# A change to a kernel

A Trainium2 kernel in raw Bass. Each change is traced through the code before it is run; then its result is given, and at the end why.

## The inputs

From the reference program:

~~~python
D_MODEL = 1024
BATCH = 1
SEQ = 512
DEPTH = 1
CTX_LEN = 256
GRID_W = 64
D_MIX = D_MODEL
D_CONV = D_MIX // 2
D_RWKV = D_MIX - D_CONV
RWKV_HEAD = 64
RWKV_HEADS = D_RWKV // RWKV_HEAD
W_LORA = 64
A_LORA = 64
G_LORA = 128
N_DIR = 2
D_FF = ((8 * D_MODEL // 3 + 127) // 128) * 128
PROJ = 3 * D_CONV + 3 * D_RWKV + W_LORA + A_LORA + G_LORA
RMS_EPS = 1e-6
GN_EPS = 64e-5
DECAY_SCALE = math.exp(-0.5)
MIX_WIDTH = D_MODEL
HG_HEADS = 4
HG_DK = 128
HG_DV = 128
HG_KEY_WIDTH = HG_HEADS * HG_DK
HG_VAL_WIDTH = HG_HEADS * HG_DV
HG_CHUNK = 64
ATT_HEADS = 8
ATT_KV_HEADS = 2
ATT_GROUP = ATT_HEADS // ATT_KV_HEADS
ATT_HD = 64
ATT_Q_WIDTH = ATT_HEADS * ATT_HD
ATT_KV_WIDTH = ATT_KV_HEADS * ATT_HD
WINDOW = 128
ATT_BLOCK = 128
HG_COLS = 2 * HG_KEY_WIDTH + 2 * HG_VAL_WIDTH
ATT_COLS = ATT_Q_WIDTH + 2 * ATT_KV_WIDTH
IN_COLS = HG_COLS + ATT_COLS
D_FF_2 = 2816
CONV_W = 3
EPS = 1e-6
_drawn_inputs = setup_inputs
def setup_inputs(seed=0):
    out = dict(first_inputs(seed))
    for name, value in second_inputs(seed + 1).items():
        if name != "x":
            out[name + "_2"] = value
    return out
def setup_inputs(seed=0):
    import zlib
    import numpy as np
    out = dict(_drawn_inputs(seed))
    spreads = {}
    factors = {'ctx': 3.706,
     'c_ctx': 8.0,
     'rw_w_up': 3.573,
     'rw_k_k': 8.0,
     'rw_k_a': 5.677,
     'rw_ln_g': 3.886,
     'rw_ln_b': 8.0,
     'ffn_conv_b': 8.0,
     'b_attn_2': 3.978,
     'hg_norm_w_2': 5.973,
     'sinks_2': 8.0,
     'norm_ffn_w_2': 3.902,
     'conv_b_2': 5.795,
     'final_norm_w_2': 2.865}
    for name, (base, spread) in spreads.items():
        noise = np.random.default_rng([zlib.crc32(name.encode()), seed]).standard_normal(out[name].shape)
        drawn = base * np.exp(spread * noise) if base else spread * noise
        out[name] = __import__('jax').numpy.asarray(drawn.astype(out[name].dtype))
    for name, factor in factors.items():
        out[name] = (out[name] * factor).astype(out[name].dtype)
    return out
~~~

## The kernel

This version passes the check below. Parts that the changes do not touch are left out, as marked.

~~~python
from contextlib import ExitStack
import numpy as np
import concourse.bass as bass
from concourse import mybir
F32 = mybir.dt.float32
F32R = mybir.dt.float32r
U32 = mybir.dt.uint32
ALU = mybir.AluOpType
ACT = mybir.ActivationFunctionType
AX = mybir.AxisListType
P = 128
D = 1024
KB = D // P
TX = 512
TC = 256
# ... lines 16 to 29 left out
LEVELS = 6
HC = 128
NH = 4
NB = TX // HC
NQ = 8
HLEV = 7
VEC = {}
_n = 0
for _name, _w in (("n1", KB), ("n2", KB), ("fin", KB), ("cs", 2 * KB), ("adab", 6 * KB), ("conva", 3 * 4),
                  ("wa0", 2 * 8), ("kk", 4), ("ka", 4), ("rk", 4), ("lng", 4), ("lnb", 4), ("fcw", FB * 10),
                  ("nmix", KB), ("nffn", KB), ("batt", 6), ("lb", 8), ("hgn", 1), ("sinks", NQ),
                  ("cw2", FB * 4), ("fin2", KB)):
    VEC[_name] = (_n, _w)
    _n += _w
# ... lines 44 to 55 stand in the diff
    def put(name, a):
        o, w = CON[name]
        c[:, o:o + w] = a.reshape(P, w)
    def both(a):
        return np.concatenate([a, a])
    put("ident", np.eye(P))
    put("ones", np.ones((P, P)))
# ... lines 63 to 68 stand in the diff
        late = 1 - d
        per = []
        for l in range(2, LEVELS + 1):
            m = (t >> l == s >> l) & (t >> (l - 1) & 1 == late)
            per.append(m[:, (np.arange(L) >> (l - 1) & 1) == d])
        maskw.append(np.stack(per, 1))
        partner = (t == (s ^ 1))
        masky1.append(partner[:, (np.arange(L) & 1) == late])
        before, upto = (t < s, t <= s) if d == 0 else (t > s, t >= s)
        masknr.append(np.concatenate([np.where(before, -1.0, 0.0), upto], 1))
        maskkr.append(np.concatenate([before, upto], 1))
    for name, a in (("maskw", maskw), ("masky1", masky1), ("masknr", masknr), ("maskkr", maskkr)):
        put(name, both(np.stack(a, 1)))
    reset = np.ones((NJ, L))
    reset[:, 0] = 0
    put("reset", np.broadcast_to(reset, (P, NJ, L)))
    t, s = np.arange(HC)[:, None], np.arange(HC)[None, :]
    level = np.stack([(t >> l == s >> l) & (t >> (l - 1) & 1 == 1) & (s >> (l - 1) & 1 == 0)
                      for l in range(1, HLEV + 1)])
    c[:, NCON:] = level.transpose(2, 0, 1).reshape(P, NLEVEL)
    return c
def band_masks():
    q, k = np.arange(HC)[:, None], np.arange(2 * HC)[None, :]
    band = (q + HC - k >= 0) & (q + HC - k < HC)
    m = np.stack([band & (k >= HC), band, band, band])
    return np.ascontiguousarray(np.where(m, 0.0, -3e38).transpose(1, 0, 2).astype(np.float32))
RING = 2
STAGES = (("ADA1", 8, 1), ("W_IN", 8, 2), ("W_INB", 1, 3), ("W_INC", 4, 4), ("ADA2", 16, 1), ("W_OUT", 4, 2),
          ("UP1", FB, 2), ("DOWN1", 16, 1), ("W_IN2", 11, 2), ("W_OUT2", 4, 2), ("UP2", FB, 2), ("DOWN2", 16, 1))
SLOT, DONE = {}, []
_n = _g = 0
for _name, _slots, _per in STAGES:
    SLOT[_name] = _g
# ... lines 102 to 108 left out
for _name, _slots, _per in STAGES:
    PIECE[_name] = _n
    for _ in range(_slots):
        if _name not in WHOLE:
            _n += 1 if _name.startswith("DOWN") else 2
            FREED.append(("w_lo", _n))
        else:
            FREED.append(("product", DONE[len(FREED)]))
# ... lines 117 to 127 left out
def two_blocks(nc, xT, ctxT, vec, con, band, w8, w11, lora, gup, outT):
    with ExitStack() as ctx:
# ... lines 130 to 132 left out
        def sem(*names):
            for name in names:
                s[name] = ctx.enter_context(nc.semaphore(name))
        banks = [ctx.enter_context(nc.psum_tensor(f"bank{b}", [P, 512], F32)) for b in range(8)]
        x = sb("x", [P, KB, TX])
        v = sb("v", [P, NVEC])
        k_ = sb("k_", [P, NCON])
        ring = sb("ring", [P, RING, 2 * KB * P])
        mod = sb("mod", [P, 6 * KB, 2])
        gains = sb("gains", [P, 3, KB])
        siluc = sb("siluc", [P, KB, 32])
# ... lines 144 to 174 left out
        w_in = pieces("w_in", *(at_s + KB * (TX + TC) + 2 * KB * P * c for c in range(2)))
# ... lines 176 to 183 left out
        w_of = {"W_IN": w_in, "W_INB": w_in, "W_INC": w_in, "W_OUT": w_out, "UP1": w_up, "W_IN2": w_in2,
# ... lines 185 to 203 left out
            return a.rearrange(f"p ({names}) -> p {names}", **{f"d{i}": n for i, n in enumerate(shape)})
        def kcol(name, *shape):
            o, w = CON[name]
            a = k_[:, o:o + w]
            if not shape:
                return a
            names = " ".join(f"d{i}" for i in range(len(shape)))
            return a.rearrange(f"p ({names}) -> p {names}", **{f"d{i}": n for i, n in enumerate(shape)})
        def spread(a, *shape):
# ... lines 213 to 218 stand in the diff
        reset = kcol("reset")
        level = k_[:, AT_LEVEL:AT_LEVEL + NLEVEL].rearrange("p (l t) -> p l t", l=HLEV)
        A1 = Area()
        kv = A1.take(9, TT)
        px = A1.take(17, TX)
        kk = A1.take(4, TT)
        y_conv, rT, g_lo = px[:, 0:4], px[:, 12:16], px[:, 16]
        y_sum, bonus = px[:, 4:8], px[:, 8:12]
        kT, vT, lowT = kv[:, 0:4], kv[:, 4:8], kv[:, 8]
# ... lines 228 to 231 left out
        ada_w = [Area(staged + 6144 + 2 * KB * P * g) for g in range(7)] + [Area(0)]
        ada_w = [a.take(2, KB, P) for a in ada_w]
        ada_row = Area(2 * KB * P).take(4, 4 * P)
# ... lines 235 to 289 left out
        q_ch = A6.take(NH, HC)
        v_st = A6.take(2, HC)
        vz = A6.take(2, 2, HC)
        pp = A6.take(NQ, 2 * HC)
        pT = A6.take(2 * NQ, HC)
        assert A6.at == at_mix
        mix = A6.take(KB, TX)
        lbv, oml = A6.take(4), A6.take(4)
# ... lines 298 to 304 stand in the diff
        sem("silu_pad", "head_sq", "head_sum", "head_rec", "head_root", "low_tanh", "conv_ready", "presets", "rkr",
            "z_mm", "gate", "pre_mm", "pre_out")
        sem("y_mean", "y_centred", "y_root_mm", "g_sig", "gate_mm", "mixed")
        per_scan = ("cum", "pe", "einv", "kt", "rt", "bh", "kd", "kh", "nr_mm", "nr", "kr_mm", "kr", "tok_mm", "tok",
                    "gu_mm", "gu", "ds_mm", "S", "y_mm", "y_out", "nx_mm", "w", "dx_mm", "X", "Y1", "Y")
        for d in range(2):
            sem(*(f"{n}{d}" for n in per_scan))
        sem("pads_clean", "gate_in", "conv", "silu", "val_free")
        sem("masks_in", "lb", "forget", "q_hg", "cum_f", "cum_scan", "f", "keys_hg", "g_silu", "pads2")
        sem("h_in", "h_d", "h_e", "h_z", "h_mm", "h_s", "h_ec", "h_qe", "h_ke", "h_ke_e", "h_kend", "h_v_mm",
            "h_v", "h_k_mm", "h_k", "h_o_mm", "h_o", "h_ds", "h_S")
        sem("a_in", "a_s_mm", "a_nm", "a_ds", "a_p", "a_es", "a_pn", "a_v_mm", "a_v", "a_t_mm", "a_t",
            "a_o_mm", "a_o")
        sem("mix2", "out")
        sem("dve_step", "act_step", "pool_step")
        class Steps:
            def __init__(self, eng, name):
                self.eng, self.sem, self.n, self.per, self.i = eng, s[name], 0, 0, 0
            def do(self, ins):
                ins.then_inc(self.sem, 1)
                self.n += 1
            def last(self):
                self.eng.wait_ge(self.sem, self.n + self.per * self.i)
# ... lines 328 to 335 left out
        def slot_ready(eng, g, i):
            eng.wait_ge(s[f"slot_in{g % 2}"], 16 * ((g - FIRST) // 2) + 16 + 16 * i)
# ... lines 338 to 346 left out
        bank = [banks[0:4], banks[4:8]]
        def four(b, at, w, of=None):
            return b[:, at:at + NJ * (of or w)].rearrange("p (j t) -> p j t", j=NJ)[:, :, 0:w]
        FIRST = SLOT["W_IN"]
# ... lines 351 to 353 left out
        def _(sp):
            def load(g, i, src, at, used):
                if used is not None:
                    sp.wait_ge(s[used[0]], used[1])
                if src is w8:
                    to = ring[:, g % 2, :].rearrange("p (c n) -> p c n", c=2)
                    ap = w8[bass.ds(2 * at + 4 * i, 2)].rearrange("c p n -> p c n")
                else:
# ... lines 362 to 371 stand in the diff
                        for u in range(2):
                            by, n0 = FREED[g + u]
                            step = FREED[g + u + 2][1] - n0
                            load(g + u, i, src, at + u, (by, n0 - step + step * i))
                if n > 2 and n % 2:
                    load(g, n // 2, src, at, FREED[g + n - 3])
            sp.dma_start(v[:, :], vec).then_inc(s["vec_in"], 16)
            def load_ada(first, n, name):
# ... lines 380 to 393 stand in the diff
            load_stage("W_INB", w8, 16)
            load_stage("W_INC", w8, 17)
            load_stage("ADA2", w8, 21)
            load_stage("W_OUT", w8, 37)
            load_stage("UP1", w8, 41)
            load_stage("DOWN1", w11, 0)
            load_stage("W_IN2", w8, 63)
            sp.wait_ge(s["normed"], 6 * KB)
            sp.dma_start(band_sb, band).then_inc(s["masks_in"], 16)
            sp.dma_start(k_[:, AT_LEVEL:AT_LEVEL + NLEVEL], con[:, NCON:]).then_inc(s["masks_in"], 16)
            load_stage("W_OUT2", w8, 74)
            load_stage("UP2", w8, 78)
            load_stage("DOWN2", w11, 16)
            for k in range(0, KB, 2):
                sp.wait_ge(s["normed"], 8 * KB + k + 2)
                sp.dma_start(outT[:, k:k + 2], x[:, k:k + 2, :]).then_inc(s["out"], 16)
            sp.wait_ge(s["out"], 16 * KB // 2)
        @block.tensor
# ... lines 412 to 432 stand in the diff
                    pe.wait_ge(s["squares"], norms[0] * KB + k + 1)
                    last = mm(bank[:, 0:t], ones, sq[:, k, :], start=k == 0, stop=k == KB - 1)
                last.then_inc(s["square_sum"], 1)
                norms[0] += 1
            def of_block(a, k):
                return a[k // 4][:, k % 4, :] if isinstance(a, list) else a[:, k, :]
            def split_product(out, w, n, hi, lo, k0, first, last, when=None):
                for k in range(n):
                    if when is not None:
                        pe.wait_ge(s[when[0]], when[1] + k + 1)
                    for m, (a, b) in enumerate(((0, lo), (1, hi), (0, hi))):
                        ins = mm(out, w[:, a, k, :], of_block(b, k0 + k),
                                 start=first and k == 0 and m == 0, stop=last and k == n - 1 and m == 2)
                ins.then_inc(s["product"], 1)
# ... lines 447 to 470 left out
            def head_sums():
                pe.wait_ge(s["head_sq"], NJ)
                pe.wait_ge(s["taken"], 27)
                for j in range(NJ):
                    for b in range(TT // P):
                        last = mm(banks[7][:, 8 * b + 2 * j:8 * b + 2 * j + 2], kk_sq[:, j, P * b:P * b + P], headpair,
# ... lines 477 to 498 left out
                        pe.wait_ge(s["w_lo"], 4 * i + n0 + 2 * m + half + 1)
                        split_product(banks[m][:, :], w_down[half], HALF, act_hi, act_lo, HALF * half,
                                      half == 0, half == 1, ("act_lo", used + HALF * half) if start else None)
                tile(0, 0)
                tile(0, 1)
                with pe.Fori(1, KB // 2) as i:
                    tile(i, 0)
                    tile(i, 1)
# ... lines 507 to 513 stand in the diff
            stage("W_INB", [(0, hx, TX), (1, hx, TX), (1, hc_, TC)], 16)
            pe.wait_ge(s["taken"], 19)
            stage("W_INC", [(0, hx, TX), (0, hc_, TC), (1, hx, TX), (1, hc_, TC)], 19, before_last=head_sums)
            def done(name, d, count):
                if count > 0:
                    pe.wait_ge(s[f"{name}{d}"], count)
            def tiles(out, lhs, rhs):
                for j in range(NJ):
                    for r in HALVES:
                        last = mm(out(j, r), lhs(j, r), rhs(j, r), start=True, stop=True)
                return last
            def kk_spread(j):
                if j:
                    pe.wait_ge(s["pre_out"], j)
                for b in range(TT // P):
                    out = banks[7][:, P * b:P * b + P] if b < 2 else banks[6][:, P * (b - 2):P * (b - 2) + P]
                    for e, r in enumerate(HALVES):
                        last = mm(out[r], stat[:, b, 2 * j + e:2 * j + e + 1].broadcast_to([P, HD]), ident, start=True,
                                  stop=True)
                last.then_inc(s["pre_mm"], 1)
            def gate_terms(i):
# ... lines 535 to 538 left out
                for k, (out, r) in enumerate(((w, HALVES[0]), (a, HALVES[1]))):
                    mm(out[:, :], up[r, d, k, j, :], lowT[r, TC:TT], start=True, stop=True)
                for k in range(2):
                    last = mm(c[:, TC * k:TC * k + TC], up[:, d, k, j, :], lowT[:, 0:TC], start=True, stop=True)
                last.then_inc(s["z_mm"], 1)
            def values_turned(i):
                pe.wait_ge(s["pre_out"], NJ + max(i - 1, 0))
                for c in range(2):
                    last = tiles(lambda j, r: banks[6 + i % 2][r, 4 * L * c + L * j:4 * L * c + L * j + L],
                                 lambda j, r: vT[r, j, L * (2 * i + c):L * (2 * i + c) + L], lambda j, r: ident[r, r])
                last.then_inc(s["pre_mm"], 1)
            def bonus_sum(j):
                pe.wait_ge(s["pre_out"], NJ + NC // 2 + j - 1)
                mm(banks[6 + j % 2][:, :], headones, rkr[:, j, :], start=True, stop=True).then_inc(s["pre_mm"], 1)
            pe.wait_ge(s["taken"], TAKEN_IN)
            pe.wait_ge(s["head_root"], 1)
            pe.wait_ge(s["lora_in"], 32)
# ... lines 556 to 574 left out
            pe.wait_ge(s["gate"], 2 * NJ)
            pe.wait_ge(s["pre_out"], 2 * NJ + NC // 2)
            pe.wait_ge(s["presets"], 8)
            def scores_b(q, d):
                sc, isx = scans[d], q >= NCC
                done("kt", d, q + 1)
                done("bh", d, q + 1)
                if isx:
                    done("rt", d, q - NCC + 1)
# ... lines 584 to 590 stand in the diff
            def scores_k(q, d):
                sc = scans[d]
                done("kh", d, q + 1)
                done("tok", d, q)
                n = 2 * L if q >= NCC else L
                tiles(lambda j, r: bank[d][1][r, 2 * L * j:2 * L * j + n], lambda j, r: sc.kh[r, j, :],
                      lambda j, r: sc.ktrt[r, q % 3, j, 0:n]).then_inc(s[f"kr_mm{d}"], 1)
            def turned(m, d):
                sc = scans[d]
                done("kr", d, m + 1)
                for k, src in enumerate((sc.bh, sc.kh)):
                    last = tiles(lambda j, r: bank[d][1][r, NJ * L * k + L * j:NJ * L * k + L * j + L],
                                 lambda j, r: src[r, j, :], lambda j, r: ident[r, r])
                last.then_inc(s[f"tok_mm{d}"], 1)
            def state_in(n, d):
# ... lines 606 to 609 left out
                for j in range(NJ):
                    out = bank[d][3][:, L * j:L * j + L]
                    for r in HALVES:
                        mm(out[r], sc.ktrt[r, n % 3, j, 0:L], sc.S[r, n % 2, j, :], start=True, stop=False)
                    for r in HALVES:
                        last = mm(out[r], sc.kr[r, n % 2, j, 0:L], v_in[r, j, :], start=False, stop=True)
# ... lines 616 to 622 left out
            def state_terms(n, d):
# ... lines 624 to 626 left out
                v_in = v_tok[:, place(d, n) // L]
                for j in range(NJ):
                    out = bank[d][3][:, L * j:L * j + L]
                    for r in HALVES:
                        mm(out[r], sc.tok[r, 0, j, :], sc.gu[r, j, :], start=True, stop=False)
                    for r in HALVES:
                        last = mm(out[r], sc.tok[r, 1, j, :], v_in[r, j, :], start=False, stop=True)
                last.then_inc(s[f"ds_mm{d}"], 1)
            def results(n, d):
# ... lines 636 to 642 stand in the diff
                    for r in HALVES:
                        mm(out[r], sc.S[r, n % 2, j, :], sc.ktrt[r, n % 3, j, L:2 * L], start=True, stop=False)
                    for r in HALVES:
                        mm(out[r], v_in[r, j, :], sc.kr[r, n % 2, j, L:2 * L], start=False, stop=False)
                    for r in HALVES:
                        last = mm(out[r], sc.gu[r, j, :], sc.nr[r, n % 2, j, L:2 * L], start=False, stop=True)
                last.then_inc(s[f"y_mm{d}"], 1)
            def nx(m, d, l):
                sc = scans[d]
# ... lines 652 to 657 left out
            def dx(m, d, l):
# ... lines 659 to 665 left out
                if l < LEVELS:
# ... lines 667 to 672 left out
            def ada_parts(n):
                done("nr", 0, n + 2)
                for u in range(2):
                    g = SLOT["ADA2"] + 2 * (n + 1) + u
                    slot_ready(pe, g, 0)
                    w = slot_view(g)
                    for k in range(KB // 2):
                        for q in range(4):
                            b = KB * (q // 2) + 4 * (q % 2) + k
                            last = mm(banks[0][32 * q:32 * q + 32, P * u:P * u + P], siluc[:, 4 * (q % 2) + k, :],
                                      w[:, b, :], start=k == 0, stop=k == KB // 2 - 1,
# ... lines 684 to 690 stand in the diff
                        last = mm(banks[4][:, 4 * u + 2 * c:4 * u + 2 * c + 2], ada_row2[:, u, :], select[:, c, :],
                                  start=True, stop=True)
                last.then_inc(s["ada_turned"], 1)
            both = (0, 1)
            for n in range(-2, NC):
                m, q = n + 1, n + 2
                inv, prep, ada = 0 <= m < NC, q < NC, -1 <= n < 7
                if n >= 0:
                    for d in both:
# ... lines 700 to 754 left out
            for j in range(NJ):
                mm(banks[j][:, :], headones, y_sum[:, j, :], start=True, stop=True).then_inc(s["y_mean"], 1)
            for j in range(NJ):
                mm(banks[4 + j][:, :], gup_sb[:, j * P:(j + 1) * P], g_lo, start=True,
                   stop=True).then_inc(s["gate_mm"], 1)
            for j in range(NJ):
                pe.wait_ge(s["head_sq"], NJ + j + 1)
                for b in range(4):
                    last = mm(banks[0][:, 8 * b + 2 * j:8 * b + 2 * j + 2], ysq[:, j, P * b:P * b + P], headpair,
# ... lines 764 to 766 left out
            for j in range(NJ):
                for b in range(4):
                    for e, r in enumerate(HALVES):
                        last = mm(banks[j][r, P * b:P * b + P], yst[:, b, j, e:e + 1].broadcast_to([P, HD]), ident,
# ... lines 771 to 781 left out
            def mixer2(i):
# ... lines 783 to 788 left out
                for j in range(4):
                    for g in range(2):
                        last = mm(banks[4 + j][:, 256 * g:256 * g + 256], q_ch[:, j, :],
# ... lines 792 to 796 left out
                for hd in range(NH):
                    last = nc.tensor.transpose(heads(banks[2])[:, hd, :], v_ch[:, hd, :], ident)
                last.then_inc(s["h_v_mm"], 1)
                for l in range(1, HLEV + 2):
# ... lines 801 to 805 left out
                    for hd in range(NH):
                        zl = zz[l % 2].rearrange("p (h t) -> p h t", h=NH)
                        if l <= HLEV:
                            last = mm(heads(b)[:, hd, :], zl[:, hd, :], zl[:, hd, :], start=True, stop=True)
                        else:
                            last = mm(heads(b)[:, hd, :], k_ch[:, hd, :], q2d(i, hd), start=True, stop=True)
# ... lines 812 to 814 left out
                for hd in range(NH):
                    last = nc.tensor.transpose(heads(banks[2])[:, hd, :], ke[:, hd, :], ident)
# ... lines 817 to 821 left out
                for hd in range(NH):
                    mm(heads(banks[3])[:, hd, :], v_tok2[:, hd, :], sT[:, hd, :], start=True, stop=False)
                    last = mm(heads(banks[3])[:, hd, :], S2[:, hd, :], qe[:, hd, :], start=False, stop=True)
                last.then_inc(s["h_o_mm"], 1)
                pe.wait_ge(s["a_pn"], i + 1)
                for b in range(4):
                    for c in range(4):
                        last = nc.tensor.transpose(heads(banks[4 + b])[:, c, :],
                                                   pp[:, 2 * b + c // 2, HC * (c % 2):HC * (c % 2) + HC], ident)
# ... lines 831 to 833 left out
                for hd in range(NH):
                    last = mm(heads(banks[3])[:, hd, :], k_tok2[:, hd, :], v_tok2[:, hd, :], start=True, stop=True)
# ... lines 836 to 838 left out
                for c in range(2):
                    last = nc.tensor.transpose(banks[4][:, HC * c:HC * c + HC], v_st[:, c, :], ident)
                last.then_inc(s["a_v_mm"], 1)
                pe.wait_ge(s["a_v"], 2 * i + 2)
                for j in range(4):
                    for n, (g, c) in enumerate(((0, 0), (0, 1), (1, 0), (1, 1))):
                        last = mm(heads(banks[5])[:, j, :], vz[:, g, c, :], pT[:, 4 * j + 2 * g + c, :],
# ... lines 846 to 855 left out
            for hd in range(NH):
                pe.wait_ge(s["head_sq"], 2 * NJ + hd + 1)
                mm(banks[hd][:, :], ones, sq2[:, hd, :], start=True, stop=True).then_inc(s["head_sum"], 1)
# ... lines 859 to 865 left out
        def _(se):
            act_f = nc.scalar.activation
            steps = Steps(se, "act_step")
            se.wait_ge(s["vec_in"], 16)
            se.wait_ge(s["silu_pad"], 1)
            act_f(siluc[:, :, 0:2], vcol("cs", KB, 2), ACT.Silu).then_inc(s["silu_c"], 1)
            def squares(src, to, after=None):
                for k in range(KB):
                    if after:
                        se.wait_ge(s[after[0]], after[1] + k + 1)
                    act_f(to[:, k, :], src[:, k, :], ACT.Square).then_inc(s["squares"], 1)
# ... lines 877 to 881 left out
            def high(w, g, blocks, at, used, i, step):
                slot_ready(se, g, i)
                se.wait_ge(s["product"], used + step * i)
                act_f(w[:, 0], slot_view(g)[:, at:at + blocks, :], ACT.Copy).then_inc(s["w_hi"], 1)
            def split_up(name, i, u, c):
                p0 = DONE[SLOT[name] - 1]
                used = p0 if isinstance(i, int) and i == 0 and u == 0 else p0 + 2 * u - 2 + c + 1
                high(w_of[name][c], SLOT[name] + u, KB, c * KB, used, i, 4)
            def split_down(name, i, m, half):
# ... lines 891 to 894 left out
                if not (start and half == 0):
                    se.wait_ge(s["product"], p0 if start else p0 + 2 * m + half - 1 + 4 * i)
                act_f(w_down[half][:, 0], slot_view(g, HALF), ACT.Copy).then_inc(s["w_hi"], 1)
            def split_first(name):
                for c in range(2):
                    split_up(name, 0, 0, c)
# ... lines 901 to 909 left out
            def split_input(to, src, ready, count):
                for k, (a, b) in enumerate(zip(to, src)):
                    se.wait_ge(s[ready], count + k + 1)
                    act_f(a, b, ACT.Copy).then_inc(s["h_hi"], 1)
            def split_normed(shift, to=hf_hi, src=hf):
                for k in range(KB):
                    se.wait_ge(s["h_f"], split_n[0] + k + 1)
                    bias = 0.0 if shift is None else shift[:, k:k + 1]
                    act_f(to[:, k, :], src[:, k, :], ACT.Copy if shift is None else ACT.Identity,
                          bias=bias).then_inc(s["h_hi"], 1)
                split_n[0] += KB
            se.wait_ge(s["ctx_in"], 16)
# ... lines 922 to 933 stand in the diff
                se.wait_ge(s["product"], product)
                act_f(to, bank, ACT.Copy, **kw).then_inc(s["taken"], 1)
            p_in = DONE[SLOT["W_IN"] - 1]
            def next_high(name, i, u, c, used, step):
                g = SLOT[name] + u + 1
                high(w_of[name][c], g, KB, c * KB, used, i, step)
            def take_x(i, u):
                for c in range(2):
                    m = 4 * i + 2 * u + c
                    next_high("W_IN", i, u, c, p_in + 2 * u + c + 1, 4)
# ... lines 944 to 986 left out
            def done(name, d, count):
                if count > 0:
                    se.wait_ge(s[f"{name}{d}"], count)
            def update_in(n, d, k):
                done("gu_mm", d, 2 * n + k + 1)
                act_f(scans[d].gu, four(bank[d][3], NJ * L * k, L), ACT.Copy,
# ... lines 993 to 1005 left out
            def tok_out(m, d):
                done("tok_mm", d, m + 1)
                done("ds_mm", d, m)
                act_f(scans[d].tok.rearrange("p k j f -> p (k j f)"), bank[d][1][:, :], ACT.Copy).then_inc(s[f"tok{d}"], 1)
            def first_result(n, d):
                done("y_mm", d, n - NCC + 1)
                at = place(d, n) - TC
                act_f(y_sum[:, :, at:at + L], four(bank[d][0], 0, L), ACT.Copy).then_inc(s[f"y_out{d}"], 1)
            def scores_out(q, d):
                done("nr_mm", d, q + 1)
                act_f(scans[d].nr[:, q % 2, :, 0:L], four(bank[d][0], 0, L, 2 * L), ACT.Copy,
                      scale=-1.0).then_inc(s[f"nr{d}"], 1)
            se.wait_ge(s["presets"], 8)
            for n in range(-2, NC):
# ... lines 1020 to 1026 left out
                if -1 <= n < 7:
                    se.wait_ge(s["product"], DONE[SLOT["ADA2"] + 2 * (n + 1) + 1])
                    act_f(ada_row2.rearrange("p u t -> p (u t)"), banks[0][:, 0:2 * P], ACT.Copy).then_inc(s["ada_row"], 1)
# ... lines 1030 to 1040 left out
            se.dma_start(x[:, :, :], xT).then_inc(s["x_in"], 16)
            for j in range(4):
                act_f(ycv[0][:, j, :], y_conv[:, j, :], ACT.Copy).then_inc(s["h_hi"], 1)
# ... lines 1044 to 1048 left out
            split_first("W_OUT")
            split_input([yrw[0][:, j, :] for j in range(NJ)], [y_rwkv[:, j, :] for j in range(NJ)], "mixed", 0)
            squares_split("W_OUT", 35)
            split_first("UP1")
            root(rstd[:, :])
            split_normed(mod[:, 3 * KB:4 * KB, 0])
            def ffn(first, up, down, taken, name):
# ... lines 1056 to 1059 left out
                def body(i, u, last=False):
# ... lines 1061 to 1063 left out
                    se.wait_ge(s["product"], p0 + 4 * i + 2 * u + 1)
                    if name == 1:
                        act_f(pad[u][:, 1:1 + GRID_H, 1:1 + GRID_W],
                              banks[2 * u][:, :].rearrange("p (y x) -> p y x", y=GRID_H),
                              ACT.Copy).then_inc(s["gate_in"], 1)
                    else:
                        act_f(pad1[u][:, 2:2 + TX], banks[2 * u][:, :], ACT.Copy).then_inc(s["gate_in"], 1)
                    if not last:
                        split_up(up, i + u, 1 - u, 0)
                    if not (start and u == 0):
                        j = 2 * i + u - 1
                        act_f(act_high(j), silu[1 - u], ACT.Copy).then_inc(s["act_hi"], 1)
# ... lines 1076 to 1083 left out
                    if last:
                        act_f(act_high(FB - 1), silu[u], ACT.Copy).then_inc(s["act_hi"], 1)
# ... lines 1086 to 1109 left out
            split_first("W_IN2")
# ... lines 1111 to 1127 left out
            se.wait_ge(s["product"], p_in2 + 21)
# ... lines 1129 to 1131 left out
            se.wait_ge(s["product"], p_in2 + 22)
# ... lines 1133 to 1140 left out
            def mixer2(i):
# ... lines 1142 to 1150 left out
                act_f(v_tok2, heads(banks[2]), ACT.Copy).then_inc(s["h_v"], 1)
# ... lines 1152 to 1166 left out
                act_f(k_tok2, heads(banks[2]), ACT.Copy).then_inc(s["h_k"], 1)
                se.wait_ge(s["h_o_mm"], i + 1)
                act_f(mix[:, 0:4, bass.ds(HC * i, HC)], heads(banks[3]), ACT.Copy).then_inc(s["h_o"], 1)
                for b in range(4):
                    se.wait_ge(s["a_t_mm"], 4 * i + b + 1)
                    act_f(pT[:, 4 * b:4 * b + 4, :], heads(banks[4 + b]), ACT.Copy).then_inc(s["a_t"], 1)
                se.wait_ge(s["a_v_mm"], i + 1)
                for g in range(2):
                    act_f(vz[:, g, :, 64 * g:64 * g + 64],
                          banks[4][:, 0:2 * HC].rearrange("p (c f) -> p c f", c=2)[:, :, 64 * g:64 * g + 64],
                          ACT.Copy).then_inc(s["a_v"], 1)
                se.wait_ge(s["a_o_mm"], i + 1)
                act_f(mix[:, 4:8, bass.ds(HC * i, HC)], heads(banks[5]), ACT.Copy).then_inc(s["a_o"], 1)
# ... lines 1180 to 1189 left out
            split_first("W_OUT2")
            for k in range(4):
                act_f(mx[0][:, 4 + k, :], mix[:, 4 + k, :], ACT.Copy).then_inc(s["h_hi"], 1)
            split_input([mx[0][:, k, :] for k in range(4)], [mix[:, k, :] for k in range(4)], "mix2", 0)
            squares_split("W_OUT2", 73)
            split_first("UP2")
            root(rstd[:, :])
            split_normed(None)
            ffn(FB, "UP2", "DOWN2", 81, 2)
            root(rstd[:, :])
        @block.gpsimd
# ... lines 1201 to 1206 stand in the diff
                nc.gpsimd.memset(sc.w6, 0.0).then_inc(s["presets"], 1)
                nc.gpsimd.memset(sc.pe[:, :, (L if d else 0):(L if d else 0) + 1], 1.0).then_inc(s["presets"], 1)
                nc.gpsimd.tensor_tensor(sc.Y1, ident[:, 0:L].unsqueeze(1).broadcast_to([P, NJ, L]),
                                        ident[:, L:P].unsqueeze(1).broadcast_to([P, NJ, L]),
                                        ALU.add).then_inc(s["presets"], 1)
            def done(name, d, count):
                if count > 0:
                    pool.wait_ge(s[f"{name}{d}"], count)
            steps = Steps(pool, "pool_step")
# ... lines 1216 to 1288 left out
        def _(dve):
# ... lines 1290 to 1298 left out
            def norm(to, src, r, gain):
                rooted()
                for k in range(KB):
                    V.scalar_tensor_tensor(to[:, k, :], src[:, k, :], gain[:, k:k + 1], r, ALU.mult,
# ... lines 1303 to 1305 left out
            def low_input(low, whole, high):
                split_n[0] += 1
                dve.wait_ge(s["h_hi"], split_n[0])
                V.tensor_tensor(low, whole, high, ALU.subtract).then_inc(s["normed"], 1)
            def norm_split(gain, shift=None, to=hf, src=x, r=rstd[:, :], parts=(hf_hi, hf_lo)):
                for k in range(KB + 1):
                    if k < KB:
                        V.scalar_tensor_tensor(to[:, k, :], src[:, k, :], gain[:, k:k + 1], r, ALU.mult,
                                               ALU.mult).then_inc(s["h_f"], 1)
                    if k > 0:
                        high, low, whole = parts[0][:, k - 1, :], parts[1][:, k - 1, :], to[:, k - 1, :]
                        if shift is None:
                            low_input(low, whole, high)
                        else:
                            split_n[0] += 1
                            dve.wait_ge(s["h_hi"], split_n[0])
                            V.scalar_tensor_tensor(low, whole, shift[:, k - 1:k], high, ALU.add,
# ... lines 1323 to 1326 left out
            def low_up(name, i, u, c):
                dve.wait_ge(s["w_hi"], 4 * i + PIECE[name] + 2 * u + c + 1)
                w = w_of[name][c]
                V.tensor_tensor(w[:, 1], slot_view(SLOT[name] + u)[:, c * KB:c * KB + KB, :], w[:, 0],
                                ALU.subtract).then_inc(s["w_lo"], 1)
            def low_down(name, i, m, half):
                dve.wait_ge(s["w_hi"], 4 * i + PIECE[name] + 2 * m + half + 1)
                w = w_down[half]
                V.tensor_tensor(w[:, 1], slot_view(SLOT[name] + half, HALF), w[:, 0],
                                ALU.subtract).then_inc(s["w_lo"], 1)
            norms_done = [0]
# ... lines 1338 to 1343 stand in the diff
            dve.wait_ge(s["mod"], 1)
            for c in range(2):
# ... lines 1346 to 1353 stand in the diff
            norm_split(gains[:, 1], mod[:, 0:8, 1], hc, ctx_sb, rstd_c[:, :], hc_)
            def low_pieces(name, n):
                def slot(i, u):
                    for c in range(2):
                        low_up(name, i, u, c)
                slot(0, 1)
                with dve.Fori(1, n // 2) as i:
                    slot(i, 0)
                    slot(i, 1)
                slot(n // 2, 0)
            def low_slot(i, u):
                for c in range(2):
                    low_up("W_IN", i, u, c)
# ... lines 1367 to 1395 left out
            low_up("W_IN", 6, 0, 0)
            low_up("W_IN", 6, 0, 1)
# ... lines 1398 to 1417 left out
            def done(name, d, count):
                if count > 0:
                    dve.wait_ge(s[f"{name}{d}"], count)
# ... lines 1421 to 1441 left out
            def w_out(m, d, l):
                sc = scans[d]
                done("nx_mm", d, 5 * m + l - 1)
                to = sc.w if l < LEVELS else sc.w6[:, :, 32 * d:32 * d + 32]
                V.tensor_tensor(to, four(bank[d][2], 0, 32), over(maskw[:, d, l - 2]), ALU.mult).then_inc(s[f"w{d}"], 1)
# ... lines 1447 to 1501 left out
            for n in range(-2, NC):
# ... lines 1503 to 1521 left out
                if ada:
                    at = 16 + 4 * (n + 1)
                    dve.wait_ge(s["ada_turned"], n + 3)
                    V.tensor_tensor(mod[:, at:at + 4, :], banks[4][:, 0:8].rearrange("p (m c) -> p m c", c=2),
                                    spread(vcol("adab")[:, at:at + 4], 4, 2), ALU.add).then_inc(s["mod"], 1)
# ... lines 1527 to 1583 left out
            for c in range(2):
                low_up("W_OUT", 0, 0, c)
# ... lines 1586 to 1589 left out
            def residual_tile(p0, p, m, bank, gate):
                dve.wait_ge(s["product"], p0 + p)
# ... lines 1592 to 1594 left out
                else:
                    V.scalar_tensor_tensor(xm, bank[:, :], mod[:, bass.ds(gate + m, 1), 0], xm, ALU.mult,
                                           ALU.add).then_inc(s["taken"], 1)
            def residual(name, gate=None):
                p0 = DONE[SLOT[name] - 1]
                for j in range(4):
                    for c in range(2):
                        if j < 3:
                            low_up(name, (j + 1) // 2, (j + 1) % 2, c)
                        residual_tile(p0 + 2 * j + c + 1, 0, 2 * j + c, banks[(2 * j + c) % 4], gate)
            dve.wait_ge(s["x_in"], 32)
            residual("W_OUT", gate=2 * KB)
            steps.do(V.scalar_tensor_tensor(gain2[:, :], mod[:, 4 * KB:5 * KB, 0], 1.0, vcol("n2"), ALU.add,
# ... lines 1608 to 1610 left out
            for c in range(2):
                low_up("UP1", 0, 0, c)
            rooted()
            norm_split(gain2, mod[:, 3 * KB:4 * KB, 0])
            def ffn(first, up, down, taps, per, gate=None):
                p0 = DONE[SLOT[up] - 1]
                def body(i, u, last=False):
                    if not last:
                        low_up(up, i + u, 1 - u, 0)
# ... lines 1620 to 1623 left out
                    if not last:
                        low_up(up, i + u, 1 - u, 1)
# ... lines 1626 to 1628 left out
                    dve.wait_ge(s["product"], p0 + 4 * i + 2 * u + 2)
# ... lines 1630 to 1682 left out
            for c in range(2):
                low_up("W_IN2", 0, 0, c)
# ... lines 1685 to 1691 left out
            for hd in range(NH):
                dve.wait_ge(s["forget"], hd + 2)
                src = pr[:, 4 + hd, :].rearrange("p (n t) -> p n t", n=NB)
                V.tensor_scalar(cumf[:, :, hd, :], src, oml[:, hd:hd + 1], lbv[:, hd:hd + 1], ALU.mult,
# ... lines 1696 to 1709 left out
            def mixer2(i):
# ... lines 1711 to 1747 left out
                def pick(l):
                    mask = (level[:, l - 1] if l <= HLEV else ident).unsqueeze(1).broadcast_to([P, NH, HC])
# ... lines 1750 to 1814 left out
            for c in range(2):
                low_up("W_OUT2", 0, 0, c)
# ... lines 1817 to 1820 left out
            for c in range(2):
                low_up("UP2", 0, 0, c)
# ... lines 1823 to 1836 left out
def _arrange(a):
    g = {n: np.asarray(v) for n, v in a.items()}
    dc = D // 2
    w_in = g["w_in"][0]
    w_in = np.concatenate([w_in[:, :4 * dc], w_in[:, 6 * dc + 128:], w_in[:, 4 * dc:6 * dc + 128]], axis=1)
    up1 = g["ffn_w_up"][0].reshape(D, 2, FB, P).transpose(0, 2, 1, 3).reshape(D, 2 * DFF)
    up2 = np.stack([g["w_gate_2"][0].reshape(D, FB, P), g["w_up_2"][0].reshape(D, FB, P)], axis=2).reshape(D, 2 * DFF)
# ... lines 1844 to 1850 left out
    ada = _tiles(g["ada_w"][0])
    w8 = np.concatenate([ada[:16], _tiles(w_in), ada[16:], _tiles(g["w_out"][0]), _tiles(up1),
# ... lines 1853 to 1859 left out
    def put(name, v):
        o, w = VEC[name]
        vec[:, o:o + w] = v.reshape(P, w)
    put("n1", _columns(g["norm1_g"]))
    put("n2", _columns(g["norm2_g"]))
    put("fin", _columns(g["final_g"]))
    put("cs", np.stack([_columns(g["c"]), _columns(g["c_ctx"])], axis=2))
    put("adab", _columns(g["ada_b"]))
    put("conva", _columns(g["conv_a_w"]))
    put("wa0", np.concatenate([_columns(g[n][0, d]) for d in range(2) for n in ("rw_w0", "rw_a0")], axis=1))
    put("kk", _columns(g["rw_k_k"]))
    put("ka", _columns(g["rw_k_a"]))
    put("rk", _columns(g["rw_r_k"]))
    put("lng", _columns(g["rw_ln_g"]))
    put("lnb", _columns(g["rw_ln_b"]))
    fcw = np.concatenate([g["ffn_conv_w"].reshape(9, FB, P), g["ffn_conv_b"].reshape(1, FB, P)])
    put("fcw", fcw.transpose(2, 1, 0))
    put("nmix", _columns(g["norm_mix_w_2"]))
    put("nffn", _columns(g["norm_ffn_w_2"]))
    put("batt", _columns(batt))
    put("lb", _columns(g["lb_logits_2"]))
    put("hgn", _columns(g["hg_norm_w_2"]))
    sinks = g["sinks_2"][0][[h for j in range(4) for h in (j, j + 4)]]
    put("sinks", np.broadcast_to(sinks, (P, NQ)))
    cw2 = np.concatenate([g["conv_w_2"].reshape(3, FB, P), g["conv_b_2"].reshape(1, FB, P)])
    put("cw2", cw2.transpose(2, 1, 0))
    put("fin2", _columns(g["final_norm_w_2"]))
    def features(x):
        return np.ascontiguousarray(x.T.reshape(KB, P, -1).transpose(1, 0, 2))
    return {
        "xT": features(g["x"][0]), "ctxT": features(g["ctx"][0]), "vec": vec, "con": constants(),
        "band": band_masks(), "w8": w8, "w11": w11,
# ... lines 1892 to 1905 left out
~~~

## The check

Each version is built for the chip and then run in the instruction-level simulator with its race detector on. The run must end, and the outputs must be finite and agree with the reference within bounds. A version can fail by a data race, a semaphore race, a deadlock, NaN or inf, wrong values, a read of memory that it has not written, or a refusal by the build. The simulator fills memory that was never written with NaN and refuses most reads of bytes that still belong to an earlier tile. The race detector takes semaphore waits and drains, with what follows from them, as order. Queue order serves between TensorE's matmuls and transposes, except in the row-tile case below; on another engine it does not order a compute instruction's write after an earlier compute instruction's read, whatever the distance. It also counts as data races, when nothing orders them, two engines on one PSUM bank and 32-partition quadrant, reads included; two matmuls from different row tiles of one tiling mode into one bank and quadrant; and two Pool instructions in which different Q7 cores both read or both write the same 16 partitions, the cores being counted from each operand's start partition. A wait on an engine's compute instruction covers its earlier compute instructions. Most reads of SBUF or PSUM bytes last written under another tensor's name are refused, padding included.

## Change 1, to the kernel above

~~~diff
--- before.py
+++ after.py
@@ -44,12 +44,13 @@
 NVEC = _n
 CON = {}
 _n = 0
-for _name, _w in (("ident", P), ("ones", P), ("headones", P), ("sel", 4), ("maskw", 2 * (LEVELS - 1) * 32),
+for _name, _w in (("ident", P), ("ones", P), ("headones", P), ("sel", 4), ("sums", 2), ("maskw", 2 * (LEVELS - 1) * 32),
                   ("masky1", 2 * 32), ("masknr", 2 * 2 * L), ("maskkr", 2 * 2 * L), ("reset", NJ * L)):
     CON[_name] = (_n, _w)
     _n += _w
 NCON = _n
 AT_LEVEL = CON["maskw"][0]
+NFIRST = CON["maskw"][0]
 NLEVEL = HLEV * HC
 def constants():
     c = np.zeros((P, NCON + NLEVEL), np.float32)
@@ -63,6 +64,7 @@
     put("headones", np.kron(np.eye(2), np.ones((HD, HD))))
     r = np.arange(P)
     put("sel", np.stack([np.stack([(r // 64 == b) & (r % 32 == q) for q in range(2)], -1) for b in range(2)], 1))
+    put("sums", np.stack([r % 32 == q for q in range(2)], -1))
     t, s = np.arange(L)[:, None], np.arange(L)[None, :]
     maskw, masky1, masknr, maskkr = [], [], [], []
     for d in range(2):
@@ -213,6 +215,7 @@
             return a.unsqueeze(len(a.shape)).broadcast_to([P, *shape])
         ident, ones, headones = kcol("ident"), kcol("ones"), kcol("headones")
         select = kcol("sel", 2, 2)
+        quarters = kcol("sums")
         headpair = headones[:, ::HD]
         maskw, masky1 = kcol("maskw", 2, LEVELS - 1, 32), kcol("masky1", 2, 32)
         masknr, maskkr = kcol("masknr", 2, 2 * L), kcol("maskkr", 2, 2 * L)
@@ -298,7 +301,7 @@
         hi, nm, dsk, den, esk = (A6.take(NQ) for _ in range(5))
         sq2 = Area(0).take(4, TX)
         yr2 = pr[:, 4:8]
-        sem("x_in", "ctx_in", "vec_in", "con_in", "lora_in", "ada_in0", "ada_in1", "ada_in2", "slot_in0", "slot_in1")
+        sem("x_in", "ctx_in", "vec_in", "con_in", "con_in2", "lora_in", "ada_in0", "ada_in1", "ada_in2", "slot_in0", "slot_in1")
         sem("product", "taken")
         sem("silu_c", "ada_row", "ada_turned", "mod", "squares", "square_sum", "mean_sq", "root", "normed")
         sem("w_hi", "w_lo", "h_f", "h_hi", "act_hi", "act_lo")
@@ -362,10 +365,10 @@
                     to = ring[:, g % 2, 0:HALF * P]
                     ap = w11[bass.ds(at + 2 * i, 1)].rearrange("c p n -> p (c n)")
                 sp.dma_start(to, ap).then_inc(s[f"slot_in{g % 2}"], 16)
-            def load_stage(name, src, at):
+            def load_stage(name, src, at, begun=0):
                 g = SLOT[name]
                 _, n, per = next(st for st in STAGES if st[0] == name)
-                for u in range(min(2, n)):
+                for u in range(begun, min(2, n)):
                     load(g + u, 0, src, at + u, FREED[g + u - 2] if g > FIRST else None)
                 if n > 3:
                     with sp.Fori(1, n // 2) as i:
@@ -380,14 +383,16 @@
                 at = staged + 6144 + 2 * KB * P * first if first < 7 else 0
                 sp.dma_start(arena[:, at:at + 2 * KB * P * n].rearrange("p (c n) -> p c n", c=2 * n),
                              w8[2 * first:2 * (first + n)].rearrange("c p n -> p c n")).then_inc(s[name], 16)
-            load_ada(0, 2, "ada_in0")
+            sp.dma_start(k_[:, 0:NFIRST], con[:, 0:NFIRST]).then_inc(s["con_in"], 16)
             sp.dma_start(ctx_sb, ctxT).then_inc(s["ctx_in"], 16)
-            load_ada(2, 3, "ada_in1")
             sp.dma_start(x[:, :, :], xT).then_inc(s["x_in"], 16)
-            load_ada(5, 2, "ada_in2")
+            load_ada(0, 3, "ada_in0")
+            load_ada(3, 3, "ada_in1")
+            load(FIRST, 0, w8, 8, None)
+            load_ada(6, 1, "ada_in2")
             load_ada(7, 1, "ada_in2")
-            sp.dma_start(k_[:, :], con[:, 0:NCON]).then_inc(s["con_in"], 16)
-            load_stage("W_IN", w8, 8)
+            load_stage("W_IN", w8, 8, 1)
+            sp.dma_start(k_[:, NFIRST:NCON], con[:, NFIRST:NCON]).then_inc(s["con_in2"], 16)
             sp.wait_ge(s["product"], DONE[SLOT["W_IN"] - 1])
             sp.dma_start(up.rearrange("p a b c d -> p (a b c d)"), lora).then_inc(s["lora_in"], 16)
             sp.dma_start(gup_sb, gup).then_inc(s["lora_in"], 16)
@@ -412,21 +417,17 @@
         def _(pe):
             mm = nc.tensor.matmul
             def ada_rows(w, out):
-                for k in range(KB):
-                    last = mm(out.rearrange("r (c m) -> r c m", c=2), siluc[:, k, 0:2], w[:, :, k, :],
-                              start=k == 0, stop=k == KB - 1)
+                for k in range(2):
+                    for q in range(4):
+                        last = mm(out[32 * q:32 * q + 32, :].rearrange("r (c m) -> r c m", c=2), siluc[:, 2 * q + k, :],
+                                  w[:, :, 2 * q + k, :], start=k == 0, stop=k == 1, tile_position=(0, 32 * q))
                 last.then_inc(s["product"], 1)
+            def ada_sums(g):
+                pe.wait_ge(s["ada_row"], g + 1)
+                for m in range(2 * g, 2 * g + 2):
+                    last = mm(banks[3][:, 2 * m:2 * m + 2], ada_row[:, m // 4, P * (m % 4):P * (m % 4) + P], quarters,
+                              start=True, stop=True)
                 return last
-            def ada_turned(row, n, out, count):
-                pe.wait_ge(s["ada_row"], count)
-                for m in range(n):
-                    last = nc.tensor.transpose(out[:, 2 * m:2 * m + 2], row(m), ident[0:2, 0:2])
-                last.then_inc(s["ada_turned"], 1)
-            pe.wait_ge(s["silu_c"], 1)
-            for g in range(8):
-                if g in (0, 2, 5):
-                    pe.wait_ge(s[f"ada_in{(0, 2, 5).index(g)}"], 16 if g < 5 else 32)
-                ada_rows(ada_w[g], banks[4 + g // 2][0:2, 2 * P * (g % 2):2 * P * (g % 2) + 2 * P])
             norms = [0]
             def sum_squares(sq, bank, t):
                 for k in range(KB):
@@ -507,7 +508,14 @@
             pe.wait_ge(s["con_in"], 16)
             sum_squares(hc, banks[0], TC)
             sum_squares(h, banks[1], TX)
-            ada_turned(lambda m: ada_row[0:2, m // 4, P * (m % 4):P * (m % 4) + P], 16, banks[3], 4)
+            pe.wait_ge(s["silu_c"], 1)
+            for g in range(8):
+                if g in (0, 3, 6):
+                    pe.wait_ge(s[f"ada_in{g // 3}"], 16 if g < 6 else 32)
+                ada_rows(ada_w[g], banks[4 + g % 4][:, 0:2 * P])
+                if g > 0:
+                    ada_sums(g - 1)
+            ada_sums(7).then_inc(s["ada_turned"], 1)
             stage("W_IN", [(0, hx, TX), (1, hx, TX)], 0, normed=0)
             pe.wait_ge(s["taken"], 16)
             pe.wait_ge(s["normed"], 2 * KB)
@@ -584,7 +592,7 @@
                 done("nr", d, q)
                 done("y_out", d, q - 2 - NCC + 1)
                 if q > 0:
-                    pe.wait_ge(s[("ada_row", "mod")[d]], (4, 1)[d] + min(q, 8))
+                    pe.wait_ge(s[("ada_row", "mod")[d]], (8, 1)[d] + min(q, 8))
                 n = 2 * L if isx else L
                 tiles(lambda j, r: bank[d][0][r, 2 * L * j:2 * L * j + n], lambda j, r: sc.bh[r, j, :],
                       lambda j, r: sc.ktrt[r, q % 3, j, 0:n]).then_inc(s[f"nr_mm{d}"], 1)
@@ -636,7 +644,7 @@
                 sc = scans[d]
                 done("gu", d, 2 * n + 2)
                 done("nr", d, min(n + 2, NC))
-                pe.wait_ge(s[("ada_row", "mod")[d]], (4, 1)[d] + min(n + 2, 8))
+                pe.wait_ge(s[("ada_row", "mod")[d]], (8, 1)[d] + min(n + 2, 8))
                 v_in = v_tok[:, place(d, n) // L]
                 for j in range(NJ):
                     out = bank[d][0][:, L * j:L * j + L]
@@ -684,7 +692,7 @@
                                       tile_position=(0, 32 * q))
                     last.then_inc(s["product"], 1)
             def ada_select(n):
-                pe.wait_ge(s["ada_row"], 4 + n + 2)
+                pe.wait_ge(s["ada_row"], 8 + n + 2)
                 done("nr", 1, n + 2)
                 for u in range(2):
                     for c in range(2):
@@ -922,12 +930,16 @@
             squares(ctx_sb, hc)
             se.wait_ge(s["x_in"], 16)
             squares(x, h)
-            for b in range(4):
-                se.wait_ge(s["product"], 2 * b + 2)
-                act_f(ada_row[0:2, b, :], banks[4 + b][0:2, :], ACT.Copy).then_inc(s["ada_row"], 1)
-            split_first("W_IN")
             root(rstd_c[:, :])
             root(rstd[:, :])
+            for g in range(8):
+                if g == 7:
+                    for c in range(2):
+                        high(w_in[c], FIRST, KB, c * KB, 5, 0, 0)
+                se.wait_ge(s["product"], g + 1)
+                at = 2 * P * (g % 2)
+                act_f(ada_row[:, g // 2, at:at + 2 * P], banks[4 + g % 4][:, 0:2 * P],
+                      ACT.Copy).then_inc(s["ada_row"], 1)
             split_normed(mod[:, 0:8, 0], hx[0], h)
             split_normed(mod[:, 0:8, 1], hc_[0], hc)
             def take(to, bank, product, **kw):
@@ -1201,6 +1213,7 @@
         def _(pool):
             nc.gpsimd.memset(siluc[:, :, :], 0.0).then_inc(s["silu_pad"], 1)
             pool.wait_ge(s["con_in"], 16)
+            pool.wait_ge(s["con_in2"], 16)
             pool.wait_ge(s["product"], DONE[SLOT["ADA2"] - 1])
             for d, sc in enumerate(scans):
                 nc.gpsimd.memset(sc.S, 0.0).then_inc(s["presets"], 1)
@@ -1338,6 +1351,8 @@
             dve.wait_ge(s["vec_in"], 16)
             mean_square(rstd_c[:, :], banks[0], TC)
             mean_square(rstd[:, :], banks[1], TX)
+            for c in range(2):
+                low_up("W_IN", 0, 0, c)
             dve.wait_ge(s["ada_turned"], 1)
             V.tensor_tensor(mod[:, 0:16, :], banks[3][:, 0:32].rearrange("p (m c) -> p m c", c=2),
                             spread(vcol("adab")[:, 0:16], 16, 2), ALU.add).then_inc(s["mod"], 1)
@@ -1346,8 +1361,6 @@
                 steps.do(V.scalar_tensor_tensor(gains[:, c, :], mod[:, 8:16, c], 1.0, vcol("n1"), ALU.add,
                                                 ALU.mult))
             steps.last()
-            for c in range(2):
-                low_up("W_IN", 0, 0, c)
             rooted()
             rooted()
             norm_split(gains[:, 0], mod[:, 0:8, 0], h, x, rstd[:, :], hx)
~~~

### Trace

1. The hunks, in order.
 - CON gains "sums" (2 columns) before "maskw"; NFIRST = CON["maskw"][0], and AT_LEVEL shifts by 2.
 - `put("sums", ...)` fills columns r%32==q; `quarters` views them.
 - Semaphore con_in2 is added.
 - `load_stage` gains `begun`.
 - The SP loads are reordered: con in two halves, ada groups 0-2, 3-5, 6, 7, with slot FIRST loaded between.
 - `ada_rows` becomes four column tiles over 128 rows with siluc's 32 columns; `ada_sums` replaces `ada_turned`.
 - PE order: norm sums first, then ada with banks 4..7 rotating by g % 4.
 - The ada_row base goes from 4 to 8 in three waits.
 - ACT: roots first, then eight ada_row copies, with W_IN's highs at g == 7.
 - Pool also waits for con_in2.
 - DVE: W_IN's lows move before ada_turned.

2. Constants. Widths before maskw: ident 128, ones 128, headones 128, sel 4, sums 2, so NFIRST = 390. `put("sums")` stacks two [128] arrays on the last axis to [128,2]; width 2 matches. AT_LEVEL = 390, and the later level load writes k_[:, 390:390+896] over the masks. The remaining widths are maskw 320, masky1 64, masknr 256, maskkr 256 and reset NJ*L = 256, totalling 1152, which exceeds 896. The old layout had the same relation, and growth is 2 columns.

3. con consumers. ident, ones, headones, sel and sums sit in the first half, under con_in 16, which PE waits for before `sum_squares(hc, banks[0], TC)`. Masks and reset sit in the second half. Pool waits con_in2 before the presets, and PE, ACT each wait `presets` 8 before scan work. Does DVE read reset or masks earlier? The `over(maskw...)` reads on DVE follow nx_mm from PE, hence presets. The reset reader's line is left out. It serves the cumulative scan, whose decay comes after the gates and W_IN's products. con_in2's DMA is queued on SP after the load_stage of W_IN but before `sp.wait_ge(s["product"], DONE[...])` and the lora loads. The gate products need `lora_in` 32. Pool's wait comes at its start, and a DVE scan over reset after `presets` is covered. This rests on unseen lines.

4. siluc. Pool memsets all of siluc, then ACT waits silu_pad and writes columns 0:2, then silu_c. PE now waits silu_c 1 and reads all 32 columns. ACT's write is ordered after the memset by silu_pad, so the zeros are covered through ACT. Pool's memset is its first instruction. Closed.

5. SP loads and FREED. `load(FIRST, 0, w8, 8, None)` takes g = FIRST, at = 8: the same source as load_stage's u = 0 with `at + u` = 8. `FIRST = SLOT["W_IN"]` is defined above, before sp's body. Previously u = 0 had FREED None as g > FIRST is false for g = FIRST; u = 1 uses FREED[g-1]. With begun = 1, u = 1 remains: g + 1 > FIRST, so it waits FREED[FIRST + 1 - 2] = FREED[7].

 What is FREED[7]? STAGES ADA1 has 8 slots; if ADA1 is in WHOLE the entry is ("product", DONE[7]) = 8. SLOT["W_IN"] = 8, so FREED[7] is product 8, and slot 9 (g % 2 = 1) waits all ada products. Slot 8 at ring parity 0 loads unconditionally. The ring buffer is separate from `arena` (`ring = sb(...)`), so no ada weights lie in it. slot_in counts: g = 8 first on slot_in0 gives 16, matched by 16*((8-8)//2)+16.

6. Ada areas. `ada_w` has groups 0..6 at staged + 6144 + 2048*g and group 7 at Area(0). `load_ada(0, 3)` covers 0-2, `load_ada(3, 3)` covers 3-5, both contiguous; 6 then 7 both raise ada_in2 to 32. PE waits at g in (0, 3, 6): ada_in0 16, ada_in1 16, ada_in2 32. All match. Only one DMA writes each of the first two semaphores; for ada_in2 the wait is the full sum.

 ada_row is Area(2*KB*P).take(4, 4*P): 2048 columns from arena column 2048. Group 7 fills 0..2047. Now ada_row is written on 128 partitions instead of 2. Do hx, h, hc, ctx_sb live at 2048..4095? Formerly partitions 0-1 were already written over the same columns, concurrently with the same squares and norms phase, so any resident there on all partitions would already have been damaged. Buffers at `staged` and beyond start after; at_s is left out.

7. ada_rows. Output `banks[4+g%4][:, 0:256]`, slice 32q:32q+32 rows, tile_position (0, 32q). Stationary siluc[:, 2q+k, :] is [128, 32], K = 128; moving w[:, :, 2q+k, :] is [128, 2, 128], 256 columns. Column tiles share row tile 0, so the Trainium skill's PSUM page allows them in one bank. For each q, k = 0 starts and k = 1 stops; start clears only quadrant q's bits. K blocks 2q+k cover 0..7. Interleaving is k outer, q inner, each quadrant its own group. The `last` increment is on the final matmul; MATMULs finish in program order (TensorE page).

 ada_sums: out[f, c] = sum over r of ada_row[r, m//4, ...]*quarters[r, c], with r % 32 == c: rows c, 32+c, 64+c, 96+c. Right sum of four quarters. Rows with r % 32 ≥ 2 hold products of zero columns, finite. m = 2g, 2g+1; ACT writes ada_row[:, g//2, 256*(g%2)...], and m//4 = g//2, P*(m%4) = 256*(g%2) for m = 2g. Match. f32 matmuls with two-column outputs are legal; `quarters` has 2 columns.

8. PSUM ordering. PE at g writes banks[4+g%4]. At g = 4 bank 4 is reused: before it, in iteration 3, ada_sums(2) waited ada_row 3, so copy 0 is done. At g = 7, ada_sums(5) waited 6, copy 3 done. Bank 3: PE writes only; DVE reads after ada_turned 1, raised on ada_sums(7)'s last matmul, which `return last` supplies. ada_turned still counts 1 before the later n+3 waits: n = -2 gives 1... `wait n+3` at n = -1 gives 2. Match.

 Next, `stage("W_IN")` writes banks. Bank 4-7 readers: copies 4..7 were awaited, as ada_sums(7) waited 8. Bank 0/1 readers are DVE mean_square; hx waits follow from normed.

9. ACT, deadlock question. root waits mean_sq from DVE; DVE waits square_sum from PE. PE issues sum_squares before ada, needing con_in and squares, which ACT issues before. So ACT roots complete. At g = 7 `high(w_in[c], FIRST, KB, c*KB, 5, 0, 0)` waits slot_in0 16 and product 5. Why 5: w_in sits at at_s + KB*(TX+TC) + 2048*c = at_s + 6144 + 2048c, for c = 0, 1. If at_s equals `staged`, w_in[0] overlays ada_w[0] and w_in[1] overlays ada_w[1]; each piece is [2, KB, P] = 2048 columns. Then product ≥ 2 suffices, and 5 covers even an area ending three groups further. By then ACT already waited product 7 at g = 6, so it is 7 at least. Group 6 and earlier are read. Group 7 lies at Area(0).

 Then w_lo: DVE low_up writes w[:, 1] inside the same 2048 columns after w_hi, before ada_turned. DVE waits w_hi 1, 2; ACT raises those at g = 7 after product 7, which needs PE only up to ada_rows(6). PE at g = 7 waits ada_row 7 for ada_sums(6): copy 6 precedes the highs. No cycle: SP's load of FIRST has no wait.

 PE's ada_rows(7) reads Area(0); does DVE's write order matter there? w_in does not reach column 0 by its printed formula.

10. Race on the ada weights for low_up: it is ordered after w_hi, after ACT's product wait. The mod and root handling: `steps.do` for gains comes first, and rooted() then counts root twice. ACT's `root` reads/writes rstd; DVE `rooted` waits later, same count. h_f order: split_normed after copies, as DVE's norm_split needs mod. DVE mean_square for both happens before low_up, so ACT's roots never wait on low_up.

11. ada_row downstream. First-phase count is now 8. scores_b uses 8 + min(q, 8); results 8 + min(n+2, 8); ada_select 8 + n + 2: ADA2's copy at n = -1 gives 9 = 8 + 1, while ada_select(n) call sites are left out; the shift of 4 mirrors 4→8. ACT's wait on product for ada_parts is unchanged: ADA1 still raises product 8 times, so DONE is unchanged.

12. x hazard. x load stays before ada_in1, with `ctx_in` and `x_in` counts unchanged. PE removed `ada_turned(..., 4)` and the initial `silu_c` wait moved; con_in remains ahead of ident. Does ACT's ada_row write meet hc or h? `squares(x, h)` are read by PE before ada_rows, and DVE norms write h only after ada_turned.

 Group 7's load at Area(0) is still unguarded, as is ada_row at 2048; what the removal changed is that PE's sum_squares now precede ada. If h or hc lay in those columns, ACT's earlier squares would meet the DMA in the old order as well.

13. Weighing. No fault follows from the printed lines. The riskiest new access is ACT's early high of W_IN over staged ada weights, closed by `se.wait_ge(s["product"], 7)` at g = 6 before it and the 2048-column pieces. The remaining exposure is an unseen early reader of `reset` or the masks without con_in2. The forecast is a pass.

Verdict before the run: it passes the check (chance of passing: 77 in 100).

### Result

The version passed the check. It also gave the right result on a Trainium2 chip.

## Why change 1 passed

A near version failed with a data race:

~~~text
PsumBankConflict: PSUM bank conflict (core 0): Activation READ(bank4) and the earlier PE WRITE(bank4) both use PSUM bank 4, partitions 0-31, and nothing orders them: the earlier instruction is PE instruction #29 and engine Activation is only synchronized with PE instructions through #24.
Prior Instruction I-401 :  PE Matmult out=[dt.float32@bank4_set+256:[[512, 32], [1, 256]]] in=[dt.float32@arena_set+27008:[[41792, 128], [1024, 2], [1, 128]], dt.float32@siluc_set+32:[[256, 128], [1, 32]]] start_tensor_calc=False stop_tensor_calc=True tile_size=(128, 32) tile_position=(0, 0) 
[cut]
~~~

From that version to this one:

~~~diff
--- before.py
+++ after.py
@@ -513,5 +513,5 @@
                 if g in (0, 3, 6):
                     pe.wait_ge(s[f"ada_in{g // 3}"], 16 if g < 6 else 32)
-                ada_rows(ada_w[g], banks[4 + g // 2][:, 2 * P * (g % 2):2 * P * (g % 2) + 2 * P])
+                ada_rows(ada_w[g], banks[4 + g % 4][:, 0:2 * P])
                 if g > 0:
                     ada_sums(g - 1)
@@ -939,5 +939,5 @@
                 se.wait_ge(s["product"], g + 1)
                 at = 2 * P * (g % 2)
-                act_f(ada_row[:, g // 2, at:at + 2 * P], banks[4 + g // 2][:, at:at + 2 * P],
+                act_f(ada_row[:, g // 2, at:at + 2 * P], banks[4 + g % 4][:, 0:2 * P],
                       ACT.Copy).then_inc(s["ada_row"], 1)
             split_normed(mod[:, 0:8, 0], hx[0], h)
~~~

The easiest place to break was PSUM traffic between PE's eight `ada_rows` groups and ACT's eight copies. ACT copies group g after `se.wait_ge(s["product"], g + 1)`, while PE may already be writing group g+1.

The near version used `banks[4 + g // 2]`, so groups 0 and 1 shared bank 4. Its message names ACT's read of bank 4 and a PE write at `+256`, `siluc_set+32`: group 1, k=1, q=0. ACT was synchronized through PE instruction #24. Counted from 1, the 16 `sum_squares` matmuls plus group 0's eight make 24, so #29 is group 1's fifth matmul. Disjoint columns do not help: the checker's rule, also on the PSUM skill page, is per bank and 32-partition quadrant.

With `banks[4 + g % 4][:, 0:2 * P]` on both sides, neighbouring groups use different banks. Bank 4 returns at g=4; before that, `ada_sums(2)` waited `ada_row` 3, so copy 0 was finished. At g=7, `ada_sums(5)` had waited `ada_row` 6, covering copy 3.

The kernel before the change also used `4 + g // 2`, but was protected by `se.wait_ge(s["product"], 2 * b + 2)`: ACT read a bank only after both its groups.

The trace in hindsight. The forecast was right. Step 8 decided it through bank reuse, though step 13 ranked the early W_IN split as riskier.

Step 5 is false: "slot 9 (g % 2 = 1) waits all ada products". In `FREED[g + u - 2] if g > FIRST else None`, g is `SLOT[name]`, equal to FIRST for W_IN, so u=1 gets None. That is harmless: the only earlier load into the ring is slot 8's, which goes to the other half (g % 2 = 0).

Step 12 is false: "x load stays before ada_in1". Formerly x came after `load_ada(2, 3, "ada_in1")`; now it precedes all ada loads.

Steps 3, 6, 9, 11 and 12 rested partly on left-out lines (the `reset` reader, `at_s`, call sites). The pass settles those doubts for the checker, and the chip gave the right result.

To carry over. When a change makes an engine drain PSUM after each matmul group instead of each pair, check that the next group targets another bank, or another quadrant, or waits on the drain first, and that a wait on the drain precedes each bank's reuse.
